# Split-precision output projection in the convolution phase, with staggered normalisation transposes

A Trainium2 kernel in raw Bass, reviewed for correctness before it was run.

## The reference

~~~python
import jax, jax.numpy as jnp
from jax import lax
import numpy as np
D_MODEL = 1024
BATCH = 1
SEQ = 1024
DEPTH = 2
N_MIXERS = 2
N_CONV_LAYERS = (DEPTH + N_MIXERS - 1) // N_MIXERS
N_MLA_LAYERS = DEPTH // N_MIXERS
CONV_WIDTH = 3
N_HEADS = 8
Q_LORA_RANK = 384
KV_LORA_RANK = 256
QK_NOPE_DIM = 128
QK_ROPE_DIM = 64
QK_HEAD_DIM = QK_NOPE_DIM + QK_ROPE_DIM
V_HEAD_DIM = 128
LATENT_DIM = Q_LORA_RANK + KV_LORA_RANK + QK_ROPE_DIM
ROPE_THETA = 10000.0
Q_BLOCK = 128
N_GROUPS = 8
EXPERTS_PER_GROUP = 8
N_EXPERTS = N_GROUPS * EXPERTS_PER_GROUP
TOP_K = 2
D_FF_EXPERT = 384
MOE_BLOCK = 128
RMS_EPS = 1e-6
MAX_POS_OFFSET = 1024
kernel_name = 'hybrid_conv_mla_hier_moe_encoder'
def rms_norm(x, w):
    xf = x.astype(jnp.float32)
    y = xf * lax.rsqrt(jnp.mean(xf * xf, axis=-1, keepdims=True) + RMS_EPS)
    return (y * w.astype(jnp.float32)).astype(x.dtype)
def rope(x, cos, sin):
    half = x.shape[-1] // 2
    x1, x2 = x[..., :half], x[..., half:]
    return jnp.concatenate([x1 * cos - x2 * sin, x2 * cos + x1 * sin], axis=-1)
def short_conv_mixer(h, w_in, conv_k, w_out):
    bcu = h @ w_in
    gb, gc, u = jnp.split(bcu, 3, axis=-1)
    z = gc * u
    zp = jnp.pad(z, ((0, 0), (1, 1), (0, 0)))
    conv = zp[:, :-2] * conv_k[0] + zp[:, 1:-1] * conv_k[1] + zp[:, 2:] * conv_k[2]
    return (gb * conv) @ w_out
def mla_mixer(h, cos, sin, w_down, q_lat_norm, kv_lat_norm, w_q_up, w_kv_up,
              q_head_norm, k_head_norm, w_out):
    b, s, _ = h.shape
    lat = h @ w_down
    q_lat = rms_norm(lat[..., :Q_LORA_RANK], q_lat_norm)
    kv_lat = rms_norm(lat[..., Q_LORA_RANK:Q_LORA_RANK + KV_LORA_RANK], kv_lat_norm)
    k_rope = lat[..., Q_LORA_RANK + KV_LORA_RANK:]
    q = (q_lat @ w_q_up).reshape(b, s, N_HEADS, QK_HEAD_DIM)
    kv = (kv_lat @ w_kv_up).reshape(b, s, N_HEADS, QK_NOPE_DIM + V_HEAD_DIM)
    k_nope, v = kv[..., :QK_NOPE_DIM], kv[..., QK_NOPE_DIM:]
    k = jnp.concatenate(
        [k_nope, jnp.broadcast_to(k_rope[:, :, None, :], (b, s, N_HEADS, QK_ROPE_DIM))], axis=-1)
    q = rms_norm(q, q_head_norm)
    k = rms_norm(k, k_head_norm)
    q = jnp.concatenate([q[..., :QK_NOPE_DIM], rope(q[..., QK_NOPE_DIM:], cos, sin)], axis=-1)
    k = jnp.concatenate([k[..., :QK_NOPE_DIM], rope(k[..., QK_NOPE_DIM:], cos, sin)], axis=-1)
    scale = QK_HEAD_DIM ** -0.5
    n_qb = s // Q_BLOCK
    q_blocks = q.reshape(b, n_qb, Q_BLOCK, N_HEADS, QK_HEAD_DIM).transpose(1, 0, 2, 3, 4)
    def attend(qb):
        scores = jnp.einsum('bqhd,bkhd->bhqk', qb, k).astype(jnp.float32) * scale
        probs = jax.nn.softmax(scores, axis=-1).astype(v.dtype)
        return jnp.einsum('bhqk,bkhd->bqhd', probs, v)
    o = lax.map(attend, q_blocks)
    o = o.transpose(1, 0, 2, 3, 4).reshape(b, s, N_HEADS * V_HEAD_DIM)
    return o @ w_out
def hier_moe(h, w_group, b_group, w_expert, b_expert, w_gate, w_up, w_down):
    b, s, d = h.shape
    t = h.reshape(b * s, d)
    n_tok = b * s
    tok_ids = jnp.arange(n_tok)
    g_logits = (t @ w_group).astype(jnp.float32)
    g_prob = jax.nn.softmax(g_logits, axis=-1)
    g_sel = jnp.argmax(g_logits + b_group.astype(jnp.float32), axis=-1)
    g_gate = g_prob[tok_ids, g_sel]
    e_logits = (t @ w_expert).astype(jnp.float32).reshape(n_tok, N_GROUPS, EXPERTS_PER_GROUP)
    e_logits = e_logits[tok_ids, g_sel]
    e_bias = b_expert.astype(jnp.float32).reshape(N_GROUPS, EXPERTS_PER_GROUP)[g_sel]
    _, e_top = lax.top_k(e_logits + e_bias, TOP_K)
    e_prob = jnp.take_along_axis(jax.nn.softmax(e_logits, axis=-1), e_top, axis=-1)
    e_prob = e_prob / jnp.sum(e_prob, axis=-1, keepdims=True)
    gate = g_gate[:, None] * e_prob
    expert_id = g_sel[:, None] * EXPERTS_PER_GROUP + e_top
    n_assign = n_tok * TOP_K
    flat_e = expert_id.reshape(n_assign).astype(jnp.int32)
    flat_tok = jnp.repeat(tok_ids.astype(jnp.int32), TOP_K)
    flat_gate = gate.reshape(n_assign)
    order = jnp.argsort(flat_e)
    se, stok, sgate = flat_e[order], flat_tok[order], flat_gate[order]
    counts = jnp.bincount(flat_e, length=N_EXPERTS)
    starts = jnp.cumsum(counts) - counts
    padded = (counts + MOE_BLOCK - 1) // MOE_BLOCK * MOE_BLOCK
    pends = jnp.cumsum(padded)
    pstarts = pends - padded
    dest = pstarts[se] + (jnp.arange(n_assign) - starts[se])
    n_blocks = -(-n_assign // MOE_BLOCK) + N_EXPERTS
    n_rows = n_blocks * MOE_BLOCK
    buf_tok = jnp.zeros((n_rows,), jnp.int32).at[dest].set(stok)
    buf_gate = jnp.zeros((n_rows,), jnp.float32).at[dest].set(sgate)
    block_expert = jnp.minimum(
        jnp.searchsorted(pends, jnp.arange(n_blocks) * MOE_BLOCK, side='right'), N_EXPERTS - 1)
    xb = t[buf_tok].reshape(n_blocks, MOE_BLOCK, d)
    def run_block(args):
        xblk, e = args
        hid = jax.nn.silu(xblk @ w_gate[e]) * (xblk @ w_up[e])
        return hid @ w_down[e]
    yb = lax.map(run_block, (xb, block_expert)).reshape(n_rows, d)
    out = jnp.zeros((n_tok, d), h.dtype).at[buf_tok].add(yb * buf_gate[:, None].astype(yb.dtype))
    return out.reshape(b, s, d)
def setup_inputs(seed: int = 0) -> dict:
    key = jax.random.key(seed)
    ks = iter(jax.random.split(key, 32))
    f32 = jnp.float32
    def w(shape, fan_in):
        return jax.random.normal(next(ks), shape, f32) * (fan_in ** -0.5)
    def gain(shape):
        return 1.0 + 0.02 * jax.random.normal(next(ks), shape, f32)
    x = jax.random.normal(next(ks), (BATCH, SEQ, D_MODEL), f32)
    offsets = jax.random.randint(next(ks), (BATCH, 1), 0, MAX_POS_OFFSET, dtype=jnp.int32)
    positions = offsets + jnp.arange(SEQ, dtype=jnp.int32)[None, :]
    nc, nm, L = N_CONV_LAYERS, N_MLA_LAYERS, DEPTH
    return {
        'x': x,
        'positions': positions,
        'conv_norm_w': gain((nc, D_MODEL)),
        'conv_w_in': w((nc, D_MODEL, 3 * D_MODEL), D_MODEL),
        'conv_k': w((nc, CONV_WIDTH, D_MODEL), CONV_WIDTH),
        'conv_w_out': w((nc, D_MODEL, D_MODEL), D_MODEL),
        'mla_norm_w': gain((nm, D_MODEL)),
        'mla_w_down': w((nm, D_MODEL, LATENT_DIM), D_MODEL),
        'mla_q_lat_norm': gain((nm, Q_LORA_RANK)),
        'mla_kv_lat_norm': gain((nm, KV_LORA_RANK)),
        'mla_w_q_up': w((nm, Q_LORA_RANK, N_HEADS * QK_HEAD_DIM), Q_LORA_RANK),
        'mla_w_kv_up': w((nm, KV_LORA_RANK, N_HEADS * (QK_NOPE_DIM + V_HEAD_DIM)), KV_LORA_RANK),
        'mla_q_head_norm': gain((nm, QK_HEAD_DIM)),
        'mla_k_head_norm': gain((nm, QK_HEAD_DIM)),
        'mla_w_out': w((nm, N_HEADS * V_HEAD_DIM, D_MODEL), N_HEADS * V_HEAD_DIM),
        'ffn_norm_w': gain((L, D_MODEL)),
        'router_w_group': w((L, D_MODEL, N_GROUPS), D_MODEL),
        'router_b_group': 0.01 * jax.random.normal(next(ks), (L, N_GROUPS), f32),
        'router_w_expert': w((L, D_MODEL, N_EXPERTS), D_MODEL),
        'router_b_expert': 0.01 * jax.random.normal(next(ks), (L, N_EXPERTS), f32),
        'exp_w_gate': w((L, N_EXPERTS, D_MODEL, D_FF_EXPERT), D_MODEL),
        'exp_w_up': w((L, N_EXPERTS, D_MODEL, D_FF_EXPERT), D_MODEL),
        'exp_w_down': w((L, N_EXPERTS, D_FF_EXPERT, D_MODEL), D_FF_EXPERT),
    }
def reference(x, positions, conv_norm_w, conv_w_in, conv_k, conv_w_out,
              mla_norm_w, mla_w_down, mla_q_lat_norm, mla_kv_lat_norm, mla_w_q_up,
              mla_w_kv_up, mla_q_head_norm, mla_k_head_norm, mla_w_out,
              ffn_norm_w, router_w_group, router_b_group, router_w_expert, router_b_expert,
              exp_w_gate, exp_w_up, exp_w_down):
    inv_freq = ROPE_THETA ** (-jnp.arange(0, QK_ROPE_DIM, 2, dtype=jnp.float32) / QK_ROPE_DIM)
    ang = positions.astype(jnp.float32)[..., None] * inv_freq
    cos = jnp.cos(ang)[:, :, None, :].astype(x.dtype)
    sin = jnp.sin(ang)[:, :, None, :].astype(x.dtype)
    for i in range(DEPTH):
        j = i // N_MIXERS
        if i % N_MIXERS == 0:
            h = rms_norm(x, conv_norm_w[j])
            x = x + short_conv_mixer(h, conv_w_in[j], conv_k[j], conv_w_out[j])
        else:
            h = rms_norm(x, mla_norm_w[j])
            x = x + mla_mixer(h, cos, sin, mla_w_down[j], mla_q_lat_norm[j], mla_kv_lat_norm[j],
                              mla_w_q_up[j], mla_w_kv_up[j], mla_q_head_norm[j],
                              mla_k_head_norm[j], mla_w_out[j])
        h = rms_norm(x, ffn_norm_w[i])
        x = x + hier_moe(h, router_w_group[i], router_b_group[i], router_w_expert[i],
                         router_b_expert[i], exp_w_gate[i], exp_w_up[i], exp_w_down[i])
    return x
_drawn_inputs = setup_inputs
def setup_inputs(seed=0):
    import zlib
    import numpy as np
    out = dict(_drawn_inputs(seed))
    spreads = {}
    factors = {'mla_norm_w': 8.0,
     'mla_q_lat_norm': 8.0,
     'mla_kv_lat_norm': 8.0,
     'mla_q_head_norm': 8.0,
     'mla_k_head_norm': 8.0,
     'router_b_group': 5.728,
     'router_b_expert': 4.174}
    for name, (base, spread) in spreads.items():
        noise = np.random.default_rng([zlib.crc32(name.encode()), seed]).standard_normal(out[name].shape)
        drawn = base * np.exp(spread * noise) if base else spread * noise
        out[name] = __import__('jax').numpy.asarray(drawn.astype(out[name].dtype))
    for name, factor in factors.items():
        out[name] = (out[name] * factor).astype(out[name].dtype)
    return out
~~~

## The kernel before

This version passed the check below.

Parts that the change does not touch are left out, as marked.

~~~python
from contextlib import ExitStack
import numpy as np
import concourse.bass as bass
from concourse import mybir
F32 = mybir.dt.float32
I32 = mybir.dt.int32
F32R = mybir.dt.float32r
ALU = mybir.AluOpType
ACT = mybir.ActivationFunctionType
X = mybir.AxisListType.X
P = 128
D, S = 1024, 1024
KD = D // P
NT = S // P
EPS = 1e-6
BANK = 512
NE, NG, EG = 64, 8, 8
NL = NG + NE
FF = 384
KF = FF // P
RANKS = 64
MAXR = 2 * S // RANKS
NH, NOPE, ROPE, VD = 8, 128, 64, 128
QD = NOPE + ROPE
QL, KVL = 384, 256
LAT = QL + KVL + ROPE
KQ, KKV = QL // P, KVL // P
AHEAD = 2
def wait(eng, sem, value):
    if isinstance(value, int) and value <= 0:
        return
    eng.wait_ge(sem, value)
class Chain:
    def __init__(self, eng, sem):
        self.eng, self.sem, self.base, self.n = eng, sem, 0, 0
    def at(self, base):
# ... lines 37 to 40 left out
    def sync(self, ins=None):
        if ins is not None:
            self.mark(ins)
        self.eng.wait_ge(self.sem, self.base + self.n)
class Core:
    def __init__(self, nc, ins, out, ctx):
        self.nc, self.ins, self.out = nc, ins, out
        def sb(name, shape, dt=F32):
            return ctx.enter_context(nc.sbuf_tensor(name, shape, dt))
# ... lines 50 to 90 left out
        self.ps = ctx.enter_context(nc.psum_tensor("ps", [P, 8, BANK], F32))
        self.h_rows = nc.dram_tensor("h_rows", [S, D], F32, kind="Internal").ap()
        self.y_rows = nc.dram_tensor("y_rows", [2 * S, D], F32, kind="Internal").ap()
    def typed(self, name, at, shape, dt):
        t = self.nc.alloc_sbuf_tensor_at(name, shape, dt, offset=self.arena_at + 4 * at)
        return t[tuple(slice(None) for _ in shape)]
# ... lines 97 to 119 left out
class Sems:
    def __init__(self, nc, tag):
        self.nc, self.tag, self.all = nc, tag, []
    def __call__(self, name):
        s = self.nc.alloc_semaphore(f"{self.tag}_{name}")
# ... lines 125 to 129 left out
class Norm:
# ... lines 131 to 166 left out
    def act_rows(self, act, t):
        c = self.c
        act.wait_ge(self.rstd_ready, t + 1)
        act.activation(c.rows[:, t % 4, :], c.x[:, t, :], ACT.Copy,
                       scale=c.rstd[:, t:t + 1]).then_inc(self.rows_ready, 1)
    def sp_store(self, sp, t):
        c = self.c
        sp.wait_ge(self.rows_ready, t + 1)
        sp.dma_start(c.h_rows[t * P:(t + 1) * P, :], c.rows[:, t % 4, :]).then_inc(self.rows_stored[t % 4], 16)
    def pe_turn(self, pe, t):
        c = self.c
        pe.wait_ge(self.rows_ready, t + 1)
# ... lines 179 to 186 left out
    def dve_evacuate(self, dve, t):
# ... lines 188 to 190 left out
        for g in range(2):
            dve.wait_ge(self.turns, 2 * t + g + 1)
            if self.route:
                if g == 0:
                    wait(dve, self.logits_ready, t - 1)
                out = c.turned[:, t % 2, 4 * g:4 * g + 4, :]
            else:
                out = c.hT[:, 4 * g:4 * g + 4, t * P:(t + 1) * P]
            dve.tensor_tensor(out, c.ps[:, self.banks[g], :].rearrange("p (a b) -> p a b", b=P),
                              bc(c.norm_w[:, self.w, 4 * g:4 * g + 4], 2, P),
                              ALU.mult).then_inc(self.evacuated, 1)
    def dve_evacuate_split(self, dve, t):
        c = self.c
        cols = slice(t * P, (t + 1) * P)
        for g in range(2):
            dve.wait_ge(self.turns, 2 * t + g + 1)
# ... lines 207 to 209 left out
        for g in range(2):
            dve.wait_ge(self.high_ready, 2 * t + g + 1)
            for j in range(4):
                k = 4 * g + j
                ins = dve.scalar_tensor_tensor(out=self.split[:, 1, k, cols], in0=c.ps[:, self.banks[g], j * P:(j + 1) * P],
                                               scalar=c.norm_w[:, self.w, k:k + 1], in1=self.split[:, 0, k, cols],
                                               op0=ALU.mult, op1=ALU.subtract)
            ins.then_inc(self.evacuated, 1)
    def pe_route(self, pe, t):
# ... lines 219 to 226 left out
    def act_logits(self, act, t):
# ... lines 228 to 230 left out
        act.activation(c.logits[:, t, :], c.ps[:, self.logit_bank, at:at + NL],
                       ACT.Copy).then_inc(self.logits_copied, 1)
    def dve_route(self, dve, t):
        c = self.c
# ... lines 235 to 250 left out
        def first_largest(out, values, s, m):
            reduce(m, values, ALU.max)
            step.sync(dve.scalar_tensor_tensor(out=s, in0=values, scalar=m, in1=c.from_last[:, :],
                                               op0=ALU.is_equal, op1=ALU.mult))
            reduce(m, s, ALU.max)
            step.sync(dve.tensor_scalar(out, s, m, None, ALU.is_equal))
        dve.wait_ge(self.logits_copied, t + 1)
        wait(dve, self.route_step, t * self.ROUTE_STEPS)
        reduce(tiny[0], lg, ALU.max, False)
        tt(small[0], lg, c.bias[:, 0:NG], ALU.add)
        first_largest(group, small[0], small[1], tiny[1])
# ... lines 262 to 264 left out
        reduce(small[3], big[1].rearrange("p g j -> p j g"), ALU.add, False)
        step.mark(dve.tensor_scalar(c.exps[:, 0, t, :], lg, tiny[0], None, ALU.subtract))
        step.sync()
        tt(small[4], small[2], small[3], ALU.add, False)
        reduce(tiny[2], small[2], ALU.max)
        step.mark(dve.tensor_scalar(c.exps[:, 1, t, :], small[2], tiny[2], None, ALU.subtract))
        first_largest(first, small[4], small[5], tiny[3])
        step.sync(dve.scalar_tensor_tensor(out=small[6], in0=first, scalar=-1e30, in1=small[4],
# ... lines 273 to 276 left out
               ALU.mult, False)
        step.sync()
        tt(c.route_big[:, 2, :], c.chosen[:, 0, t, :], c.chosen[:, 1, t, :], ALU.add, False)
        for k in range(2):
            step.mark(dve.tensor_scalar(c.coded[:, k, t, :], c.chosen[:, k, t, :], c.code[:, k, t:t + 1], None,
                                        ALU.mult))
        step.sync()
        tt(c.earlier[:, t + 1, :], c.earlier[:, t, :], c.route_big[:, 2, :], ALU.add)
        assert step.n == self.ROUTE_STEPS, step.n
    ROUTE_STEPS = 29
def load_router(eng, c, layer, sem):
    eng.dma_start(c.bias[:, 0:NG], c.ins["router_b_group"][layer].partition_broadcast(P)).then_inc(sem, 16)
    eng.dma_start(c.bias[:, NG:NL], c.ins["router_b_expert"][layer].partition_broadcast(P)).then_inc(sem, 16)
    eng.dma_start(c.w_router[:, :, 0:NG],
                  c.ins["router_w_group"][layer].rearrange("(k p) g -> p k g", p=P)).then_inc(sem, 16)
    eng.dma_start(c.w_router[:, :, NG:NL],
                  c.ins["router_w_expert"][layer].rearrange("(k p) e -> p k e", p=P)).then_inc(sem, 16)
def conv_phase(c):
    nc, ins = c.nc, c.ins
    sems = Sems(nc, "conv")
    HIGH, LOW = 0, 1
    hT_split = c.typed("hT_split", 0, [P, 2, KD, S], F32R)
    w_split = c.typed("w_split", 2 * KD * S, [P, 3, 2, KD, P], F32R)
    piece = c.carve(c.whole_arena[:, 2 * KD * S + 6 * KD * P:])
    w_raw = piece(2, KD, P)
    taps = piece(KD, 3)
    w_out = c.arena[:, 0:2 * KD * S].rearrange("p (h k s) -> p h k s", h=2, s=S)[:, :, :, 0:BANK]
    yT = c.hT
    piece = c.carve(c.rows[:, :, :].rearrange("p a d -> p (a d)"))
    z = piece(S + 2)
    acc = piece(S)
    gb = piece(S)
    gc = c.turned[:, 0, :, :].rearrange("p k m -> p (k m)").rearrange("p (h m) -> p h m", h=2)
    HT = S // BANK
    UNITS = 3 * KD
    x_loaded = [sems(f"x_loaded{t}") for t in range(NT)]
    w_raw_loaded = [sems(f"w_raw_loaded{i}") for i in range(2)]
    w_high_ready = sems("w_high_ready")
    w_low_ready = sems("w_low_ready")
    unit_used = [sems(f"unit_used{j}") for j in range(2)]
    w_out_loaded = sems("w_out_loaded")
    gain_loaded = sems("gain_loaded")
    small_loaded = sems("small_loaded")
    consts = sems("consts")
    z_edges = sems("z_edges")
    products = sems("products")
    g_copied = sems("g_copied")
    z_half = sems("z_half")
    conv_step = sems("conv_step")
    y_ready = sems("y_ready")
    out_products = sems("out_products")
    x_added = sems("x_added")
    earlier_cleared = sems("earlier_cleared")
    norm0 = Norm(c, sems, 0, False, (6, 7), split=hT_split)
    norm1 = Norm(c, sems, 1, True, (6, 7), logit_bank=5)
    w_in_dram = ins["conv_w_in"][0].rearrange("(k p) (j c m) -> p k j c m", p=P, j=3, m=P)
    with nc.Block() as block:
        @block.sync
        def _(sp):
            def gain(i, name, row):
                sp.dma_start(c.norm_w[:, i, :], ins[name][row].rearrange("(k p) -> p k", p=P)).then_inc(
                    gain_loaded if i == 0 else small_loaded, 16)
            gain(0, "conv_norm_w", 0)
            for t in range(NT):
                sp.dma_start(c.x[:, t, :], ins["x"][0, t * P:(t + 1) * P, :]).then_inc(x_loaded[t], 16)
            def load_unit(ct, j, slot):
                sp.dma_start(w_raw[:, slot, :, :], w_in_dram[:, :, j, bass.ds(ct, 1), :]
                             .rearrange("p k a m -> p (k a) m")).then_inc(w_raw_loaded[slot], 16)
            load_unit(0, 0, 0)
            load_unit(0, 1, 1)
            for j in range(3):
                sp.dma_start(taps[:, :, j], ins["conv_k"][0, j].rearrange("(k p) -> p k", p=P)).then_inc(small_loaded, 16)
            gain(1, "ffn_norm_w", 0)
            gain(2, "mla_norm_w", 0)
            gain(3, "ffn_norm_w", 1)
            for layer in range(2):
                for half in range(2):
                    sp.dma_start(c.xw[:, layer, :, half],
                                 ins["ffn_norm_w"][layer, half * BANK:(half + 1) * BANK]
                                 .rearrange("(p j) -> p j", j=4)).then_inc(small_loaded, 16)
            load_router(sp, c, 0, small_loaded)
            def load_units(pair, n):
                for v in range(n):
                    sp.wait_ge(w_low_ready, 6 * pair + v + 1)
                    load_unit(2 * pair + (v + 2) // 3, (v + 2) % 3, v % 2)
            with sp.Fori(0, KD // 2 - 1) as pair:
                load_units(pair, 6)
            load_units(KD // 2 - 1, 4)
            sp.wait_ge(products, HT * KD - 1)
            for h in range(2):
                sp.dma_start(w_out[:, h, :, :], ins["conv_w_out"][0].rearrange("(k p) (h d) -> h p k d", p=P, h=2)[h]
                             ).then_inc(w_out_loaded, 16)
            for t in range(NT):
                norm1.sp_store(sp, t)
            for t in range(4):
                sp.wait_ge(norm1.rows_stored[t], 16 * NT // 4)
        @block.gpsimd
        def _(pool):
            step = Chain(pool, consts)
            step.mark(pool.memset(c.ident[:, :], 0.0))
            step.mark(pool.memset(c.ones[:, :], 1.0))
            step.mark(pool.memset(c.before[:, :], 1.0))
            step.mark(pool.memset(c.minus_half[:, :], -0.5))
            step.mark(pool.memset(c.upper_half[:, :], -1.0))
            step.mark(pool.iota(c.rank_of_col[:, :, :], [[0, 2], [1, RANKS]], base=0, channel_multiplier=0,
                                allow_small_or_imprecise_dtypes=True))
            step.mark(pool.iota(c.code[:, :, :], [[S, 2], [P, NT]], base=1, channel_multiplier=1,
                                allow_small_or_imprecise_dtypes=True))
            step.mark(pool.iota(c.from_last[:, :], [[-1, EG]], base=EG, channel_multiplier=0,
                                allow_small_or_imprecise_dtypes=True))
            step.mark(pool.iota(c.round_start[:, :], [[RANKS, MAXR]], base=0, channel_multiplier=0,
                                allow_small_or_imprecise_dtypes=True))
            step.sync()
            step.mark(pool.affine_select(out=c.ident[:, :], in_=c.ident[:, :], compare_op=ALU.not_equal, fill=1.0,
                                         base=0, pattern=[[-1, P]], channel_multiplier=1))
            step.mark(pool.affine_select(out=c.before[:, :], in_=c.before[:, :], compare_op=ALU.is_gt, fill=0.0,
                                         base=0, pattern=[[1, P]], channel_multiplier=-1))
            step.mark(pool.affine_select(out=c.upper_half[:, :], in_=c.upper_half[:, :], compare_op=ALU.is_ge,
                                         fill=-2.0, base=-RANKS, pattern=[[0, 1]], channel_multiplier=1))
            def low_part(u, j, slot):
                pool.wait_ge(w_high_ready, u + 1)
                pool.tensor_tensor(w_split[:, j, LOW, :, :], w_raw[:, slot, :, :], w_split[:, j, HIGH, :, :],
                                   ALU.subtract).then_inc(w_low_ready, 1)
            for t in range(NT - 1):
                norm0.pool_rstd(pool, t)
            low_part(0, 0, 0)
            low_part(1, 1, 1)
            norm0.pool_rstd(pool, NT - 1)
            for u in range(2, 6):
                low_part(u, u % 3, u % 2)
            with pool.Fori(1, KD // 2) as pair:
                for v in range(6):
                    low_part(pair * 6 + v, v % 3, v % 2)
            for t in range(NT):
                norm1.pool_rstd(pool, t)
        N_CONST = 12
        @block.scalar
        def _(act):
            def high_part(pair, v):
                j, ct = v % 3, 2 * pair + v // 3
                act.wait_ge(w_raw_loaded[v % 2], 48 * pair + 16 * (v // 2 + 1))
                if j < 2:
                    wait(act, unit_used[j], ct)
                else:
                    wait(act, products, HT * ct)
                act.activation(w_split[:, j, HIGH, :, :], w_raw[:, v % 2, :, :], ACT.Copy).then_inc(w_high_ready, 1)
            for t in range(NT + 2):
                if t < NT:
                    act.wait_ge(x_loaded[t], 16)
                    norm0.act_squares(act, t)
                if t >= 2:
                    norm0.act_rows(act, t - 2)
                if t == NT - 2:
                    high_part(0, 0)
                    high_part(0, 1)
            def copies(pair, i, ends=False):
                ct = 2 * pair + i
                for h in range(HT):
                    n = HT * ct + h
                    act.wait_ge(products, n + 1)
                    wait(act, z_half, n - 1)
                    act.activation(gc[:, h, :], c.ps[:, 3 * h + 1, :], ACT.Copy).then_inc(g_copied, 1)
                    wait(act, y_ready, ct)
                    act.activation(gb[:, h * BANK:(h + 1) * BANK], c.ps[:, 3 * h, :], ACT.Copy).then_inc(g_copied, 1)
                    if not ends:
                        for j in ((0, 1), (2,))[h]:
                            high_part(pair + i, 3 * (1 - i) + j)
            high_part(0, 2)
            act.wait_ge(norm0.turns, 2 * NT)
            copies(0, 0)
            copies(0, 1)
            with act.Fori(1, KD // 2 - 1) as pair:
                for i in range(2):
                    copies(pair, i)
            copies(KD // 2 - 1, 0)
            copies(KD // 2 - 1, 1, ends=True)
            for t in range(NT + 2):
                if t < NT:
                    act.wait_ge(x_added, 2 * t + 2)
                    norm1.act_squares(act, t)
                    norm1.act_rows(act, t)
                if t >= 2:
                    norm1.act_logits(act, t - 2)
        @block.vector
        def _(dve):
            dve.wait_ge(gain_loaded, 16)
            for t in range(NT + 3):
                if t < NT:
                    norm0.dve_var(dve, t)
                if t >= 3:
                    norm0.dve_evacuate(dve, t - 3)
            dve.memset(z[:, 0:1], 0.0).then_inc(z_edges, 1)
            dve.memset(z[:, S + 1:S + 2], 0.0).then_inc(z_edges, 1)
            dve.wait_ge(z_edges, 2)
            dve.wait_ge(small_loaded, 16 * 14)
            step = Chain(dve, conv_step)
            def conv_tile(ct, i):
                step.at((ct + i) * 3)
                for h in range(HT):
                    n = HT * (ct + i) + h
                    dve.wait_ge(g_copied, 2 * n + 1)
                    dve.tensor_tensor(z[:, 1 + h * BANK:1 + (h + 1) * BANK], gc[:, h, :],
                                      c.ps[:, 3 * h + 2, :], ALU.mult).then_inc(z_half, 1)
                dve.wait_ge(z_half, HT * (ct + i) + HT)
                tap = taps[:, bass.ds(ct + i, 1), :].rearrange("p a j -> p (a j)")
                step.sync(dve.tensor_scalar(acc, z[:, 0:S], tap[:, 0:1], None, ALU.mult))
                step.sync(dve.scalar_tensor_tensor(out=acc, in0=z[:, 1:S + 1], scalar=tap[:, 1:2], in1=acc,
                                                   op0=ALU.mult, op1=ALU.add))
                step.sync(dve.scalar_tensor_tensor(out=acc, in0=z[:, 2:S + 2], scalar=tap[:, 2:3], in1=acc,
                                                   op0=ALU.mult, op1=ALU.add))
                dve.wait_ge(g_copied, 2 * HT * (ct + i + 1))
                dve.tensor_tensor(yT[:, bass.ds(ct + i, 1), :].rearrange("p a s -> p (a s)"), acc, gb,
                                  ALU.mult).then_inc(y_ready, 1)
                dve.wait_ge(y_ready, ct + i + 1)
            with dve.Fori(0, KD // 2) as pair:
                ct = pair * 2
                for i in range(2):
                    conv_tile(ct, i)
            def add(t):
                for h in range(2):
                    n = 2 * t + h
                    dve.wait_ge(out_products, n + 1)
                    xt = c.x[:, t, h * BANK:(h + 1) * BANK]
                    dve.tensor_tensor(xt, xt, c.ps[:, n % 4, :], ALU.add).then_inc(x_added, 1)
            dve.wait_ge(out_products, 1)
            dve.memset(c.earlier[:, 0, :], 0.0).then_inc(earlier_cleared, 1)
            dve.wait_ge(earlier_cleared, 1)
            for t in range(NT + 2):
                if t < NT:
                    add(t)
                if 1 <= t <= NT:
                    norm1.dve_evacuate(dve, t - 1)
                if t < NT:
                    norm1.dve_var(dve, t)
                if t >= 2:
                    norm1.dve_route(dve, t - 2)
        @block.tensor
        def _(pe):
            pe.wait_ge(consts, N_CONST)
            for t in range(NT // 2):
                norm0.pe_turn(pe, t)
            def multiply(ct):
                for h in range(HT):
                    n = HT * ct + h
                    wait(pe, z_half, n - 1)
                    wait(pe, g_copied, 2 * (n - 1))
                    if isinstance(n, int) and n < HT:
                        pe.wait_ge(norm0.evacuated, 2 * NT // HT * (n + 1))
                    for j in range(3):
                        if h == 0:
                            pe.wait_ge(w_low_ready, 3 * ct + j + 1)
                        for k in range(KD):
                            for a, b in ((HIGH, HIGH), (HIGH, LOW), (LOW, HIGH)):
                                last = pe.matmul(c.ps[:, 3 * h + j, :], w_split[:, j, a, k, :],
                                                 hT_split[:, b, k, h * BANK:(h + 1) * BANK],
                                                 start=(k == 0 and a == b), stop=(k == KD - 1 and a == LOW))
                        if h == 1 and j < 2:
                            last.then_inc(unit_used[j], 1)
                    last.then_inc(products, 1)
                    if isinstance(n, int) and n == 0:
                        for t in range(NT // 2, NT):
                            norm0.pe_turn(pe, t)
            multiply(0)
            multiply(1)
            with pe.Fori(1, KD // 2) as pair:
                for i in range(2):
                    multiply(pair * 2 + i)
            pe.wait_ge(y_ready, KD)
            pe.wait_ge(w_out_loaded, 32)
            pe.wait_ge(small_loaded, 16 * 14)
            for t in range(NT + 2):
                if t < NT:
                    for h in range(2):
                        n = 2 * t + h
                        wait(pe, x_added, n - 3)
                        for k in range(KD):
                            last = pe.matmul(c.ps[:, n % 4, :], yT[:, k, t * P:(t + 1) * P], w_out[:, h, k, :],
                                             start=(k == 0), stop=(k == KD - 1))
                        last.then_inc(out_products, 1)
                if 1 <= t <= NT:
                    norm1.pe_turn(pe, t - 1)
                if t >= 2:
                    norm1.pe_route(pe, t - 2)
    sems.clear()
def moe_phase(c, layer, last):
    nc, ins = c.nc, c.ins
    sems = Sems(nc, f"moe{layer}")
    piece = c.carve()
    w_gate = piece(2, 2, 4 * FF)
    w_up = piece(2, 2, 4 * FF)
    w_down = piece(2, KF, D)
    assert 3 * 2 * D <= piece.at[0]
    gathered = piece(2, BANK)
    xT = piece(2, 4, 2, RANKS)
    gate_up = piece(2, FF)
    silu = piece(2, KF, RANKS)
    hidden = piece(2, KF, RANKS)
    y = piece(2, BANK)
    rank = piece(2, NT)
    gates = piece(2, NT)
# ... lines 577 to 615 left out
    summed = sems("summed")
    x_added = sems("x_added")
    stored = sems("stored")
    norm = None if last else Norm(c, sems, 2, False, (0, 1))
    def done(g):
        return g + 1 + AHEAD
# ... lines 622 to 627 left out
    y_halves = c.y_rows.rearrange("t (h d) -> (t h) d", h=2)
    def rounds(eng):
        eng.wait_ge(rounds_ready, 1)
        return eng.value_load(n_rounds[0:1, 0:1], min_val=1, max_val=MAXR)
    with nc.Block() as block:
        @block.sync
        def _(sp):
# ... lines 635 to 654 left out
            for t in range(NT):
                if t >= 3:
                    sp.wait_ge(x_added, t - 2)
                src = c.y_rows.rearrange("(k t p) d -> t p k d", k=2, p=P)[t]
                sp.dma_start(y_pair[:, t % 3, :, :], src).then_inc(y_pair_loaded[t % 3], 16)
            if last:
                for t in range(NT):
                    sp.wait_ge(x_added, t + 1)
                    sp.dma_start(c.out[0, t * P:(t + 1) * P, :], c.x[:, t, :]).then_inc(stored, 16)
                sp.wait_ge(stored, 16 * NT)
# ... lines 665 to 713 left out
        def _(act):
# ... lines 715 to 718 left out
            def expert(g, slot):
                act.wait_ge(gate_up_products, g + done(0))
                act.wait_ge(h_turned, g + free(0))
                act.activation(gate_up[:, slot, :], c.ps[:, 2 + slot, 0:FF], ACT.Copy).then_inc(gate_up_copied, 1)
                act.wait_ge(h_turned, g + done(0))
                act.wait_ge(hidden_ready, g + free(0))
# ... lines 725 to 727 left out
                act.wait_ge(y_stored, g + free(0))
                act.activation(y[:, slot, :], c.ps[:, 6 + slot, :], ACT.Copy).then_inc(y_copied, 1)
            with act.Fori(0, count) as r:
                with act.Fori(0, NE // 2) as pair:
# ... lines 732 to 734 left out
            act.wait_ge(gates_ready, 1)
            for t in range(NT + (2 if norm else 0)):
                if t < NT:
                    act.wait_ge(y_pair_loaded[t % 3], 16 * (t // 3 + 1))
                    first = y_pair[:, t % 3, 0, :]
                    act.activation(first, first, ACT.Copy, scale=gates[:, 0, t:t + 1]).then_inc(first_scaled, 1)
                if norm and 1 <= t < NT + 1:
                    act.wait_ge(x_added, t)
                    norm.act_squares(act, t - 1)
                if norm and t >= 2:
                    norm.act_rows(act, t - 2)
        @block.vector
        def _(dve):
# ... lines 748 to 784 left out
            PER_ROUND = 7
# ... lines 786 to 832 left out
            def combine(t):
# ... lines 834 to 837 left out
                dve.wait_ge(summed, t + 1)
                dve.tensor_tensor(c.x[:, t, :], c.x[:, t, :], y0, ALU.add).then_inc(x_added, 1)
            for t in range(NT + (3 if norm else 0)):
                if t < NT:
# ... lines 842 to 921 left out
def attention_phase(c):
# ... lines 923 to 982 left out
    HR = ROPE // 2
    SCALE = float(QD) ** -0.5
# ... lines 985 to 1030 left out
    TWO_PI = 2 * np.pi
    PI_A = float(np.float32(6.28125))
    PI_B = float(np.float32(np.round((TWO_PI - PI_A) * 2**22) / 2**22))
    PI_C = float(np.float32(TWO_PI - PI_A - PI_B))
    ROUND = 1.5 * 2.0**23
    PI_MAX = float(np.nextafter(np.float32(np.pi), np.float32(0)))
    LAST = NH - 1
    PROB_BANKS = ((5, 6), (6, 5))
    with nc.Block() as block:
        @block.sync
        def _(sp):
# ... lines 1042 to 1051 left out
            sp.wait_ge(up_products, NH * NT)
            sp.dma_start(w_out, ins["mla_w_out"][0].rearrange("(k p) d -> p k d", p=P)).then_inc(out_w_loaded, 16)
            for t in range(NT):
                norm.sp_store(sp, t)
# ... lines 1056 to 1085 left out
        def _(act):
# ... lines 1087 to 1089 left out
            for t in range(NT + 1):
                if t < NT:
# ... lines 1092 to 1096 left out
                    act.activation(lat_junk[:, t % 2, QL:], c.ps[:, b, 0:KVL], ACT.Square,
                                   accum_out=lat_sumsq[:, t, 1:2]).then_inc(lat_squares, 1)
                    act.activation(k_raw[:, t, :], c.ps[:, b, KVL:KVL + ROPE], ACT.Copy).then_inc(lat_scaled, 1)
                if t >= 1:
                    u = t - 1
# ... lines 1102 to 1108 left out
            def squares(p, slot):
                act.wait_ge(up_products, p + 1)
                wait(act, rows_ready, p - 1)
                wait(act, v_copied, p - 1)
                act.activation(raw[:, slot, :], c.ps[:, 4, 0:QD + NOPE + VD], ACT.Copy).then_inc(raw_copied, 1)
                act.wait_ge(raw_copied, p + 1)
                act.activation(junk[slot][:, 0:QD], raw[:, slot, 0:QD], ACT.Square,
# ... lines 1116 to 1124 left out
            def copy_probs(s, i, q):
                act.wait_ge(probs_turned[1], s + 1)
                wait(act, pair_products, q - 1)
                act.activation(probsT[:, (i // 2) % 2, 4:8, (i % 2) * P:(i % 2 + 1) * P],
                               c.ps[:, PROB_BANKS[i % 2][1], :].rearrange("p (a m) -> p a m", m=P),
                               ACT.Copy).then_inc(probsT_ready[1], 1)
            def copy_out(q, h, j):
                act.wait_ge(pair_products, q + 1)
                act.activation(oT[:, bass.ds(h, 1), j * 2 * P:(j + 1) * 2 * P].rearrange("p a m -> p (a m)"),
                               c.ps[:, 7, 0:2 * P], ACT.Copy).then_inc(pair_copied, 1)
            def step(h, i, par, first=False, ends=False):
                s = h * NT + i
# ... lines 1137 to 1160 left out
            for t in range(NT + 2):
                if t < NT:
                    act.wait_ge(x_added, 2 * t + 2)
                    norm.act_squares(act, t)
                    norm.act_rows(act, t)
# ... lines 1166 to 1168 left out
        def _(dve):
# ... lines 1170 to 1180 left out
            trig.sync(dve.scalar_tensor_tensor(out=turns_, in0=angle, scalar=TWO_PI / 4, in1=turns_,
                                               op0=ALU.add, op1=ALU.add))
            dve.tensor_scalar(angle, angle, PI_MAX, -PI_MAX, ALU.min, ALU.max).then_inc(sin_in, 1)
            dve.tensor_scalar(turns_, turns_, PI_MAX, -PI_MAX, ALU.min, ALU.max).then_inc(sin_in, 1)
            lat = Chain(dve, lat_step)
            for t in range(NT + 2):
# ... lines 1187 to 1253 left out
            def find_max(s, slot):
                dve.wait_ge(scores, s + 1)
                dve.tensor_reduce(row_max[:, slot, :], c.ps[:, 2 * slot:2 * slot + 2, :].rearrange("p a b -> p (a b)"),
                                  X, ALU.max).then_inc(max_found, 1)
                dve.wait_ge(max_found, s + 1)
                dve.tensor_scalar(minus_max[:, slot, :], row_max[:, slot, :], -SCALE, None,
# ... lines 1260 to 1307 left out
            def add(t):
                for h in range(2):
                    n = 2 * t + h
                    dve.wait_ge(out_products, n + 1)
                    xt = c.x[:, t, h * BANK:(h + 1) * BANK]
                    dve.tensor_tensor(xt, xt, c.ps[:, n % 4, :], ALU.add).then_inc(x_added, 1)
            dve.wait_ge(out_products, 1)
            dve.memset(c.earlier[:, 0, :], 0.0).then_inc(earlier_cleared, 1)
            dve.wait_ge(earlier_cleared, 1)
# ... lines 1317 to 1326 left out
        def _(pe):
            def turn_latents(t):
                pe.wait_ge(lat_scaled, min(3 * t + 4, 3 * NT))
                for g, (k0, n) in enumerate(((0, KQ), (KQ, KKV))):
                    wait(pe, latT_ready, 2 * t + g - 1)
                    for j in range(n):
                        last = pe.transpose(c.ps[:, 5 + g, j * P:(j + 1) * P],
                                            lat_rows[:, t % 2, (k0 + j) * P:(k0 + j + 1) * P], c.ident[:, :])
                    last.then_inc(lat_turned, 1)
            pe.wait_ge(lat_w_loaded, 16)
            for t in range(NT + 1):
                if t < NT:
                    wait(pe, lat_scaled, 3 * t - 2 if t >= 2 else 0)
                    a, b = 2 * (t % 2), 2 * (t % 2) + 1
                    for bank, m0, m1 in ((a, 0, QL), (b, QL, LAT)):
                        for k in range(KD):
                            last = pe.matmul(c.ps[:, bank, 0:m1 - m0], c.hT[:, k, t * P:(t + 1) * P],
                                             w_lat[:, k, m0:m1], start=(k == 0), stop=(k == KD - 1))
                        last.then_inc(lat_products, 1)
                if t >= 1:
                    turn_latents(t - 1)
            def up(p, h, i):
# ... lines 1349 to 1356 left out
                for k in range(KKV):
                    last = pe.matmul(c.ps[:, 4, QD:QD + NOPE + VD], latT[:, KQ + k, lat_cols],
                                     wkv[:, k, bass.ds(h, 1), :].rearrange("p a m -> p (a m)"),
                                     start=(k == 0), stop=(k == KKV - 1))
                last.then_inc(up_products, 1)
            def turn_qk(p, slot, bank):
                pe.wait_ge(rows_ready, p + 1)
# ... lines 1364 to 1366 left out
                for j in range(2):
                    at = 2 * NOPE + j * ROPE
                    last = pe.transpose(c.ps[0:ROPE, bank, (2 + j) * P:(3 + j) * P], rows[:, at:at + ROPE], c.ident[:, :])
                last.then_inc(qk_turned, 1)
            def score(s, h, par, i, slot):
                wait(pe, exps, s - 1)
# ... lines 1373 to 1376 left out
                for half in range(2):
# ... lines 1378 to 1380 left out
                    last = pe.matmul(c.ps[:, 2 * slot + half, :], ropeT[0:ROPE, par, 0, q], ropeT[0:ROPE, par, 1, keys],
                                     start=False, stop=True)
                last.then_inc(scores, 1)
            def turn_probs(s, i):
                pe.wait_ge(probs_ready, s + 1)
                for g in range(2):
                    wait(pe, probsT_ready[1 - g], s)
                    for j in range(4):
                        kt = 4 * g + j
                        last = pe.transpose(c.ps[:, PROB_BANKS[i % 2][g], j * P:(j + 1) * P],
                                            probs[:, i % 2, kt * P:(kt + 1) * P], c.ident[:, :])
                    last.then_inc(probs_turned[g], 1)
            def weigh(q, h, par, j):
                pe.wait_ge(v_copied, NT * h + NT)
# ... lines 1395 to 1397 left out
                for kt in range(NT):
                    last = pe.matmul(c.ps[:, 7, 0:2 * P], v[:, par, kt, :], probsT[:, j % 2, kt, :],
                                     start=(kt == 0), stop=(kt == NT - 1))
                last.then_inc(pair_products, 1)
            def step(h, i, par, first=False, ends=False):
                s = h * NT + i
# ... lines 1404 to 1457 left out
            for t in range(NT + 2):
                if t < NT:
                    for h in range(2):
                        n = 2 * t + h
                        wait(pe, x_added, n - 3)
                        for k in range(KD):
                            last = pe.matmul(c.ps[:, n % 4, :], oT[:, k, t * P:(t + 1) * P],
                                             w_out[:, k, h * BANK:(h + 1) * BANK],
                                             start=(k == 0), stop=(k == KD - 1))
                        last.then_inc(out_products, 1)
                if 1 <= t <= NT:
                    norm.pe_turn(pe, t - 1)
# ... lines 1470 to 1480 left out
NAMES = ["x", "positions", "conv_norm_w", "conv_w_in", "conv_k", "conv_w_out", "mla_norm_w", "mla_w_down",
# ... lines 1482 to 1484 left out
def kernel(**inputs):
# ... lines 1486 to 1489 left out
    for name in NAMES:
        a = np.ascontiguousarray(inputs[name])
        arrays[f"in_{name}"] = a
        aps[name] = nc.dram_tensor(f"in_{name}", a.shape, mybir.dt.from_np(a.dtype), kind="ExternalInput").ap()
    out = nc.dram_tensor("out", inputs["x"].shape, F32, kind="ExternalOutput").ap()
# ... lines 1495 to 1498 left out
~~~

## The change

The change moves seven of the eight token tiles of the convolution mixer's output projection from plain fp32 matmuls to three F32R products of high and low parts, as the input projection already does. ACT rounds `conv_w_out` and each tile of `yT` to a high part. DVE and GpSimd subtract to form the low parts, and all of it sits in arena space that the input projection has finished with. Tile 0 stays in fp32 so that PE has work while the parts are made, and the late `norm0.pe_turn` calls are spread through the first product to hide their latency.

~~~diff
--- before.py
+++ after.py
@@ -294,13 +294,17 @@
 def conv_phase(c):
     nc, ins = c.nc, c.ins
     sems = Sems(nc, "conv")
     HIGH, LOW = 0, 1
+    PARTS = ((HIGH, HIGH), (HIGH, LOW), (LOW, HIGH))
     hT_split = c.typed("hT_split", 0, [P, 2, KD, S], F32R)
     w_split = c.typed("w_split", 2 * KD * S, [P, 3, 2, KD, P], F32R)
     piece = c.carve(c.whole_arena[:, 2 * KD * S + 6 * KD * P:])
     w_raw = piece(2, KD, P)
     taps = piece(KD, 3)
+    w_out_high = hT_split[:, :, :, BANK:]
+    w_out_low = c.typed("w_out_low", 2 * KD * S, [P, 2, KD, BANK], F32R)
+    y_split = hT_split[:, HIGH, :, 0:BANK].rearrange("p k (i a m) -> p i a k m", i=2, a=2)
     w_out = c.arena[:, 0:2 * KD * S].rearrange("p (h k s) -> p h k s", h=2, s=S)[:, :, :, 0:BANK]
     yT = c.hT
     piece = c.carve(c.rows[:, :, :].rearrange("p a d -> p (a d)"))
     z = piece(S + 2)
@@ -313,9 +317,13 @@
     w_raw_loaded = [sems(f"w_raw_loaded{i}") for i in range(2)]
     w_high_ready = sems("w_high_ready")
     w_low_ready = sems("w_low_ready")
     unit_used = [sems(f"unit_used{j}") for j in range(2)]
-    w_out_loaded = sems("w_out_loaded")
+    w_out_loaded = [sems(f"w_out_loaded{h}") for h in range(2)]
+    w_out_high_ready = sems("w_out_high_ready")
+    w_out_low_ready = [sems(f"w_out_low_ready{h}") for h in range(2)]
+    y_high_ready = sems("y_high_ready")
+    y_low_ready = sems("y_low_ready")
     gain_loaded = sems("gain_loaded")
     small_loaded = sems("small_loaded")
     consts = sems("consts")
     z_edges = sems("z_edges")
@@ -329,8 +337,14 @@
     earlier_cleared = sems("earlier_cleared")
     norm0 = Norm(c, sems, 0, False, (6, 7), split=hT_split)
     norm1 = Norm(c, sems, 1, True, (6, 7), logit_bank=5)
     w_in_dram = ins["conv_w_in"][0].rearrange("(k p) (j c m) -> p k j c m", p=P, j=3, m=P)
+    def low_w_out(eng, h):
+        for q in range(2):
+            eng.wait_ge(w_out_high_ready, 2 * h + q + 1)
+            ks = slice(4 * q, 4 * q + 4)
+            eng.tensor_tensor(w_out_low[:, h, ks, :], w_out[:, h, ks, :], w_out_high[:, h, ks, :],
+                              ALU.subtract).then_inc(w_out_low_ready[h], 1)
     with nc.Block() as block:
         @block.sync
         def _(sp):
             def gain(i, name, row):
@@ -364,9 +378,9 @@
             load_units(KD // 2 - 1, 4)
             sp.wait_ge(products, HT * KD - 1)
             for h in range(2):
                 sp.dma_start(w_out[:, h, :, :], ins["conv_w_out"][0].rearrange("(k p) (h d) -> h p k d", p=P, h=2)[h]
-                             ).then_inc(w_out_loaded, 16)
+                             ).then_inc(w_out_loaded[h], 16)
             for t in range(NT):
                 norm1.sp_store(sp, t)
             for t in range(4):
                 sp.wait_ge(norm1.rows_stored[t], 16 * NT // 4)
@@ -406,9 +420,17 @@
                 low_part(u, u % 3, u % 2)
             with pool.Fori(1, KD // 2) as pair:
                 for v in range(6):
                     low_part(pair * 6 + v, v % 3, v % 2)
+            low_w_out(pool, 1)
+            def low_y(t):
+                pool.wait_ge(y_high_ready, t)
+                pool.tensor_tensor(y_split[:, t % 2, LOW], yT[:, :, t * P:(t + 1) * P], y_split[:, t % 2, HIGH],
+                                   ALU.subtract).then_inc(y_low_ready, 1)
+            low_y(1)
             for t in range(NT):
+                if t + 2 < NT:
+                    low_y(t + 2)
                 norm1.pool_rstd(pool, t)
         N_CONST = 12
         @block.scalar
         def _(act):
@@ -449,9 +471,20 @@
                 for i in range(2):
                     copies(pair, i)
             copies(KD // 2 - 1, 0)
             copies(KD // 2 - 1, 1, ends=True)
+            for h in range(2):
+                act.wait_ge(w_out_loaded[h], 16)
+                for q in range(2):
+                    ks = slice(4 * q, 4 * q + 4)
+                    act.activation(w_out_high[:, h, ks, :], w_out[:, h, ks, :], ACT.Copy).then_inc(w_out_high_ready, 1)
+            def high_y(t):
+                act.wait_ge(out_products, max(1, 2 * t - 2))
+                act.activation(y_split[:, t % 2, HIGH], yT[:, :, t * P:(t + 1) * P], ACT.Copy).then_inc(y_high_ready, 1)
+            high_y(1)
             for t in range(NT + 2):
+                if t + 2 < NT:
+                    high_y(t + 2)
                 if t < NT:
                     act.wait_ge(x_added, 2 * t + 2)
                     norm1.act_squares(act, t)
                     norm1.act_rows(act, t)
@@ -497,8 +530,9 @@
                     n = 2 * t + h
                     dve.wait_ge(out_products, n + 1)
                     xt = c.x[:, t, h * BANK:(h + 1) * BANK]
                     dve.tensor_tensor(xt, xt, c.ps[:, n % 4, :], ALU.add).then_inc(x_added, 1)
+            low_w_out(dve, 0)
             dve.wait_ge(out_products, 1)
             dve.memset(c.earlier[:, 0, :], 0.0).then_inc(earlier_cleared, 1)
             dve.wait_ge(earlier_cleared, 1)
             for t in range(NT + 2):
@@ -514,8 +548,9 @@
         def _(pe):
             pe.wait_ge(consts, N_CONST)
             for t in range(NT // 2):
                 norm0.pe_turn(pe, t)
+            turn_before = {(0, 4): 4, (1, 2): 5, (1, 7): 6, (2, 4): 7}
             def multiply(ct):
                 for h in range(HT):
                     n = HT * ct + h
                     wait(pe, z_half, n - 1)
@@ -525,35 +560,49 @@
                     for j in range(3):
                         if h == 0:
                             pe.wait_ge(w_low_ready, 3 * ct + j + 1)
                         for k in range(KD):
-                            for a, b in ((HIGH, HIGH), (HIGH, LOW), (LOW, HIGH)):
+                            if isinstance(n, int) and n == 0 and (j, k) in turn_before:
+                                norm0.pe_turn(pe, turn_before[j, k])
+                            for a, b in PARTS:
                                 last = pe.matmul(c.ps[:, 3 * h + j, :], w_split[:, j, a, k, :],
                                                  hT_split[:, b, k, h * BANK:(h + 1) * BANK],
                                                  start=(k == 0 and a == b), stop=(k == KD - 1 and a == LOW))
                         if h == 1 and j < 2:
                             last.then_inc(unit_used[j], 1)
                     last.then_inc(products, 1)
-                    if isinstance(n, int) and n == 0:
-                        for t in range(NT // 2, NT):
-                            norm0.pe_turn(pe, t)
             multiply(0)
             multiply(1)
             with pe.Fori(1, KD // 2) as pair:
                 for i in range(2):
                     multiply(pair * 2 + i)
-            pe.wait_ge(y_ready, KD)
-            pe.wait_ge(w_out_loaded, 32)
+            def out_product(t, h):
+                n = 2 * t + h
+                wait(pe, x_added, n - 3)
+                if t == 0:
+                    pe.wait_ge(w_out_loaded[h], 16)
+                    for k in range(KD):
+                        if n == 0 and k == KD - 1:
+                            pe.wait_ge(y_ready, KD)
+                        last = pe.matmul(c.ps[:, n % 4, :], yT[:, k, t * P:(t + 1) * P], w_out[:, h, k, :],
+                                         start=(k == 0), stop=(k == KD - 1))
+                else:
+                    pe.wait_ge(y_low_ready, t)
+                    pe.wait_ge(w_out_low_ready[h], 2)
+                    for k in range(KD):
+                        for a, b in PARTS:
+                            w = (w_out_high, w_out_low)[b]
+                            last = pe.matmul(c.ps[:, n % 4, :], y_split[:, t % 2, a, k, :], w[:, h, k, :],
+                                             start=(k == 0 and a == b), stop=(k == KD - 1 and a == LOW))
+                last.then_inc(out_products, 1)
+            pe.wait_ge(z_half, HT * KD - 1)
+            pe.wait_ge(g_copied, 2 * (HT * KD - 1))
+            pe.wait_ge(y_ready, KD - 1)
             pe.wait_ge(small_loaded, 16 * 14)
             for t in range(NT + 2):
                 if t < NT:
                     for h in range(2):
-                        n = 2 * t + h
-                        wait(pe, x_added, n - 3)
-                        for k in range(KD):
-                            last = pe.matmul(c.ps[:, n % 4, :], yT[:, k, t * P:(t + 1) * P], w_out[:, h, k, :],
-                                             start=(k == 0), stop=(k == KD - 1))
-                        last.then_inc(out_products, 1)
+                        out_product(t, h)
                 if 1 <= t <= NT:
                     norm1.pe_turn(pe, t - 1)
                 if t >= 2:
                     norm1.pe_route(pe, t - 2)
~~~

## The check

The check is the build for the chip, then a run in the instruction-level simulator with its race detector on. The run must end, and the outputs must be finite and agree with the reference within bounds. The ways it can end:

A. it passes
B. a data race: two accesses to the same memory (SBUF, PSUM or DRAM) that nothing orders, a PSUM bank conflict among them
C. a semaphore race: a wait that different increments can meet, or an increment or clear that is not ordered with a wait and can change what the wait sees
D. deadlock or hang: instructions wait on each other for ever, whether the build finds the cycle, the simulator stops, or the run times out
E. NaN or inf turns up in an output or on the way
F. wrong values: finite, but they differ from the reference by more than the check allows
G. a read of memory that was never written or still holds another tile's data, or an access out of bounds
H. the build refuses the kernel: no space, an operand or instruction that the hardware rules do not allow, or a check of the builder such as low-precision accumulation
I. the chip stops the program with an error

## The review, before the run

**Memory map** (fp32 words per partition, from `arena_at`).
- `hT_split` is 0–16383 and `w_split` is 16384–22527. `w_raw` is 22528–24575, and `taps` starts at 24576.
- `w_out_low` is 16384–24575, so it covers `w_split` and `w_raw` and stops at `taps`.
- `w_out_high` is columns 512–1023 of both planes of `hT_split`.
- Raw `w_out[:, h]` is columns 0–511 of plane h.
- `y_split` is columns 0–511 of plane HIGH, the same bytes as raw `w_out[:, 0]`. Slot 1 HIGH is columns 256–383 and slot 1 LOW is 384–511.

**Least trusted: `y_split` over raw `w_out[:, 0]`.** Three engines read `w_out[:, 0]`:
- ACT, for the high part.
- PE, in product n = 0.
- DVE, in `low_w_out(dve, 0)`.

The first overwrite is `high_y(1)`, guarded by `act.wait_ge(out_products, max(1, 2 * t - 2))`, which is `out_products >= 1`. That covers PE's read.

For DVE's read, trace what `out_products = 1` implies. PE's n = 0 waits on `z_half`, `g_copied`, `small_loaded`, `w_out_loaded[0]` and `y_ready >= KD`. DVE makes the eighth `y_ready` increment in `conv_tile`, before it enters `low_w_out`. PE waits on `w_out_low_ready[h]` only in the `else` branch, for t >= 1.

ACT itself waits on `products`, `y_ready >= 7`, `w_out_loaded` and `out_products`. None of these follows DVE's subtraction. The only edge between the two engines here is `w_out_high_ready`, which runs from ACT to DVE.

So DVE's reads of `w_out[:, 0, ks, :]` and ACT's write of columns 256–383 are unordered. `low_y(1)` on GpSimd inherits the gap for columns 384–511, because `y_high_ready` adds no DVE edge. `high_y(2)` waits for `out_products >= 2`. Product n = 1 needs no `x_added`, so the gap remains there too.

By duration DVE probably finishes first: two subtractions of 2048 elements at about 2.3 µs, against three more ACT copies at about 1.9 µs each. Values may therefore be right, but that is timing and not order. The Trainium skill's architecture page says engines run in parallel and synchronise only through semaphores. A wait on `w_out_low_ready[0] >= 2` before `high_y(1)` would close it.

**Checked and found safe**
- `w_out_high` over `hT_split`: ACT's last `copies` waited for `products >= 16`, so every input product is done.
- `w_out_low` over `w_split` and `w_raw`: both writers wait on `w_out_high_ready`, which follows that same wait.
- Raw loads: after `products >= 15` only the upper columns are still read. `w_out[:, 1]` is never overwritten.
- `w_out_high_ready` reaches 4 and is waited for at 1–4. Each `w_out_low_ready[h]` reaches 2 from one engine.
- `y_split` slot reuse: t = 3 waits for `out_products >= 4`, so tile 1's products are finished. LOW follows through `y_high_ready`.
- PSUM: n = 0, 1, 2 use banks 0–2, released by `z_half >= 15` and `g_copied >= 30`. Bank 3 is released through `y_ready >= KD`. Later reuse has `x_added >= n - 3`.
- `yT`: seven channel tiles are ready before n = 0 and the eighth is awaited at `k == KD - 1`.
- Early turns write banks 6 and 7, while product 0 writes 0–2. Product 0 needs only columns 0–511, covered by `evacuated >= 8`.
- Deadlock: ACT makes y(2) before its `x_added` wait. Tile 1 needs y(1) only, and `high_y(3)` waits for tile 1. No cycle was found.
- dtypes follow the existing `w_split` pattern. Dropping low × low costs little accuracy.

Chances: A 12%, B 80%, C 2%, D 2%, E 0.5%, F 1.5%, G 1%, H 1%, I 0%.

Forecast: B

## The result

The version failed with a data race.

~~~text
RaceCondition: Single-core race (core 0)
WRITE(hT_split_49) without proper synchronization with prior op READ(arena) which is DVE instruction #139, but this WRITE is only synchronized with DVE instructions through #138.
Prior Instruction I-830 : DVE TensorTensor wait:S[conv_w_out_high_ready]>=1 out=[dt.float32r@w_out_low_51_set:[[8192, 128], [1, 2048]]] in=[dt.float32@arena_set:[[28300, 128], [1024, 4], [1, 512]], dt.float32r@hT_split_49_set+512:[[16384, 128], [1024, 4], [1, 512]]] op=AluOpType.subtract  update:S[conv_w_out_low_ready0]++1
Current Instruction I-488 : ACT Activation wait:S[conv_out_products]>=1 out=[dt.float32r@hT_split_49_set+256:[[16384, 128], [1024, 8], [1, 128]]] in=[dt.float32@hT_set+128:[[8192, 128], [1024, 8], [1, 128]], 0, 1, 0] func=ActivationFunctionType.Copy  update:S[conv_y_high_ready]++1
~~~

## The repair

A later version passed the same check. Against the failing version:

~~~diff
--- before.py
+++ after.py
@@ -474,18 +474,19 @@
             copies(KD // 2 - 1, 1, ends=True)
             for h in range(2):
                 act.wait_ge(w_out_loaded[h], 16)
                 for q in range(2):
                     ks = slice(4 * q, 4 * q + 4)
                     act.activation(w_out_high[:, h, ks, :], w_out[:, h, ks, :], ACT.Copy).then_inc(w_out_high_ready, 1)
             def high_y(t):
                 act.wait_ge(out_products, max(1, 2 * t - 2))
                 act.activation(y_split[:, t % 2, HIGH], yT[:, :, t * P:(t + 1) * P], ACT.Copy).then_inc(y_high_ready, 1)
+            act.wait_ge(w_out_low_ready[0], 2)
             high_y(1)
             for t in range(NT + 2):
                 if t + 2 < NT:
                     high_y(t + 2)
                 if t < NT:
                     act.wait_ge(x_added, 2 * t + 2)
                     norm1.act_squares(act, t)
                     norm1.act_rows(act, t)
                 if t >= 2:
~~~

## Why

**The overlap.** `y_split` is a view of `hT_split[:, HIGH, :, 0:BANK]`, and raw `w_out` is a view of the same arena words. Plane 0, columns 0–511, therefore holds `w_out[:, 0]` and later the split `y` tiles.

In the layout `"p k (i a m) -> p i a k m"`, slot 1 HIGH is columns 256–383 and slot 1 LOW is 384–511.

**The two instructions.**
- I-830 waits for `conv_w_out_high_ready>=1`, which is `2 * h + q + 1` with h = 0, q = 0. It is the first subtraction of `low_w_out(dve, 0)`. It reads the arena from word 0, pattern `[1024, 4], [1, 512]`: `w_out[:, 0, 0:4, :]`.
- I-488 waits for `conv_out_products>=1` and writes `hT_split` at +256, pattern `[1024, 8], [1, 128]`. Its input starts at `hT` +128, tile 1. It is `high_y(1)`.

They share columns 256–383 of k = 0 to 3.

**Why nothing orders them.** ACT's edge comes from PE. Product n = 0 increments `out_products` after `pe.wait_ge(y_ready, KD)`, so ACT knows that DVE finished its eighth `y_ready` multiply. `low_w_out(dve, 0)` comes after that multiply in DVE's order.

PE waits on `w_out_low_ready[h]` only in the `else` branch, for t >= 1, so `out_products = 1` says nothing of the subtraction. `w_out_high_ready` runs the other way, from ACT to DVE.

This fits "DVE instruction #139" against "only synchronized with DVE instructions through #138": the multiply is the last compute instruction before the subtraction. The numbers cannot be counted out, because lines are omitted.

Other pairs have the same gap by the code, though the run stopped at the first report. One is the q = 1 subtraction against `high_y(1)` for k = 4 to 7. Another is `low_y(1)` on GpSimd, whose wait on `y_high_ready` adds no DVE edge. `high_y(2)` and `low_y(2)` have it too, because product n = 1 waits for neither `x_added` nor `w_out_low_ready`.

**The repair.** One line does the work: `act.wait_ge(w_out_low_ready[0], 2)` before `high_y(1)`. Both increments of that semaphore come from DVE's two subtractions, attached to the instructions themselves, so the value 2 means that every DVE read of `w_out[:, 0]` is complete.
- Each `high_y` follows the wait in ACT's program.
- Each `low_y(t)` on GpSimd waits for `y_high_ready >= t`, so it inherits the edge.
- PE's read of `w_out[:, 0]` was already covered by `out_products >= 1`.

This is a cure, since the missing order is now a real wait. No cycle arises: the ACT copies behind `g_copied` and `w_out_high_ready` all precede the new wait, and the repaired version passed. The repair changes no other line.

**Unrelated.** The `turn_before` schedule, `PARTS`, the split of `w_out_loaded` into two semaphores and `low_w_out(pool, 1)` do not cause the overlap. GpSimd's call reads plane 1 and plane 1's high part, where `y_split` has nothing.

**Not settled.** The report shows a missing order, not that bytes were read after being overwritten. The numerical agreement of the unrepaired version was not run.

## On a chip

By the code, harm on a chip is possible: no semaphore makes ACT wait for the subtraction, and a late DVE read would put a `y` value minus `w_out_high` into `w_out_low`, giving finite wrong projection results in tiles 1 to 7. The Trainium skill's SBUF page adds that a DVE instruction with two SBUF inputs can be blocked for the whole of a GpSimd instruction that reads SBUF, so `low_w_out(pool, 1)` could delay DVE while ACT goes on. No chip run is shown.

## The review in hindsight

The review named the failing pair, the missing edge and the wait that the repair uses. The deciding step was to ask what `out_products = 1` implies. It found that PE's chain ends at `y_ready >= KD`, before `low_w_out`, and that PE "waits on `w_out_low_ready[h]` only in the `else` branch".

There is a real flaw: "By duration DVE probably finishes first". That sets two subtractions against "three more ACT copies", as if DVE started right after ACT's first copy. But DVE enters `low_w_out` only after its eighth `conv_tile`, while ACT's last `wait(act, y_ready, ct)` asks for 7. ACT can therefore be well into its four copies, or through them, when DVE begins. After the eighth `y_ready`, product n = 0 may need no more than its last k before `out_products` rises.

The estimate also leaves out the shared SBUF port, over which `low_w_out(pool, 1)` can hold DVE up. The lean towards correct values was thus weaker than stated. It did not touch the forecast, because the review rested it on order and not on timing.

## What to carry to other kernels

When a change puts new data over a buffer, list every engine that reads the old contents and find, for each one, what orders its last read before the new writes of every engine that writes there, such as a semaphore edge, an explicit drain or a barrier. A new reader added in the same change is easily missed, because older waits stop at that engine's earlier instruction, as `y_ready` did here. An edge from writer to reader, such as `w_out_high_ready`, does not order the reverse direction, and estimated durations are no substitute for a wait.
